# A change to a kernel

A Trainium2 kernel in raw Bass for eight cores. Each change is traced through the code before it is run; then its result is given, and at the end why.

## The inputs

From the reference program:

~~~python
D_MODEL = 1024
BATCH = 4
SEQ = 4096
DEPTH = 2
CHUNK = 64
CONV_WIDTH = 3
D_CONV = 1024
D_GMLP = 1024
GMLP_BLOCK = 128
N_GROUPS_GMLP = 8
D_POOL = 1024
POOL_WINDOWS = (2, 4, 8, 16)
POOL_GROUP = D_POOL // len(POOL_WINDOWS)
N_BRANCHES = 3
D_FF = 2816
D_IN = 3 * D_CONV + 2 * D_GMLP + D_POOL + N_BRANCHES * D_MODEL
ALPHA = (2 * DEPTH) ** 0.25
BETA = (8 * DEPTH) ** -0.25
LN_EPS = 1e-5
kernel_name = "hybrid_conv_gmlp_pool_deepnorm_adaln"
def setup_inputs(seed: int = 0) -> dict:
    key = jax.random.key(seed)
    ks = jax.random.split(key, 26)
    f32 = jnp.float32
    def nrm(k, shape, s):
        return jax.random.normal(k, shape, f32) * s
    L = DEPTH
    w_in_scale = D_MODEL ** -0.5
    return {
        "x": nrm(ks[0], (BATCH, SEQ, D_MODEL), 1.0),
        "c": nrm(ks[1], (BATCH, D_MODEL), 1.0),
        "w_ada": nrm(ks[2], (L, D_MODEL, 6 * D_MODEL), 0.5 * D_MODEL ** -0.5),
        "b_ada": nrm(ks[3], (L, 6 * D_MODEL), 0.02),
        "w_in": nrm(ks[4], (L, D_MODEL, D_IN), w_in_scale),
        "b_in": nrm(ks[5], (L, D_IN), 0.01),
        "conv_a": nrm(ks[6], (L, CONV_WIDTH, D_CONV), 0.5),
        "w_a_out": nrm(ks[7], (L, D_CONV, D_MODEL), D_CONV ** -0.5),
        "ln_v_g": 1.0 + nrm(ks[8], (L, D_GMLP), 0.02),
        "ln_v_b": nrm(ks[9], (L, D_GMLP), 0.02),
        "w_spatial": nrm(ks[10], (L, N_GROUPS_GMLP, GMLP_BLOCK, GMLP_BLOCK), 0.5 * GMLP_BLOCK ** -0.5),
        "b_spatial": 1.0 + nrm(ks[11], (L, N_GROUPS_GMLP, GMLP_BLOCK), 0.02),
        "w_b_out": nrm(ks[12], (L, D_GMLP, D_MODEL), D_GMLP ** -0.5),
        "w_pool": nrm(ks[13], (L, len(POOL_WINDOWS), POOL_GROUP, POOL_GROUP), POOL_GROUP ** -0.5),
        "pool_scale": 1.0 + nrm(ks[14], (L, D_POOL), 0.02),
        "w_o": nrm(ks[15], (L, D_MODEL, D_MODEL), BETA * D_MODEL ** -0.5),
        "ln1_g": 1.0 + nrm(ks[16], (L, D_MODEL), 0.02),
        "ln1_b": nrm(ks[17], (L, D_MODEL), 0.02),
        "w_up": nrm(ks[18], (L, D_MODEL, 2 * D_FF), w_in_scale),
        "b_up": nrm(ks[19], (L, 2 * D_FF), 0.01),
        "conv_ffn": nrm(ks[20], (L, CONV_WIDTH, D_FF), 0.5),
        "conv_ffn_b": nrm(ks[21], (L, D_FF), 0.01),
        "w_down": nrm(ks[22], (L, D_FF, D_MODEL), BETA * D_FF ** -0.5),
        "ln2_g": 1.0 + nrm(ks[23], (L, D_MODEL), 0.02),
        "ln2_b": nrm(ks[24], (L, D_MODEL), 0.02),
    }
~~~

## The kernel

This version passes the check below. Parts that the changes do not touch are left out, as marked.

~~~python
import numpy as np
from contextlib import ExitStack
import concourse.bass as bass
import concourse.mybir as mybir
from concourse.bass_utils import run_bass_kernel_spmd
F32 = mybir.dt.float32
BF16 = mybir.dt.bfloat16
AF = mybir.ActivationFunctionType
ALU = mybir.AluOpType
ESZ = {F32: 4, BF16: 2}
D = 1024
SEQ = 4096
NBATCH = 4
DEPTH = 2
DFF = 2816
NFC = DFF // 128
ALPHA = (2 * DEPTH) ** 0.25
EPS = 1e-5
POOL_W = (2, 4, 8, 16)
TT = 1152
TOK_IN = 2 * TT
TOK_OUT = 2048
LEAD = 16
ROWE = 1168
SEGE = 400
NW = 9
NROW = 5
NSEG = 8
NLN = 6
SLOT = 2048
V_BIN = 0
V_BADA = 72
V_CONVA = 120
V_LN1G = 144
V_LN1B = 152
V_LN2G = 160
V_LN2B = 168
V_BUP = 176
V_CONVF = 220
V_CONVFB = 286
V_LNVG = 308
V_LNVB = 316
NV = 324
# ... lines 44 to 46 left out
    def chunk(mat, cc, nk=8):
        for k in range(nk):
            blocks.append((mat, k, cc))
    def close():
        assert len(blocks) % 16 == 0
        for i in range(0, len(blocks), 16):
            plan.append(("B", blocks[i:i + 16]))
        del blocks[:]
# ... lines 55 to 84 left out
PLAN = slot_plan()
NPLAN = len(PLAN)
WHERE = {}
# ... lines 88 to 99 left out
    run = 1
# ... lines 101 to 112 left out
    if ap.tensor.name == "PS":
# ... lines 114 to 116 left out
    def __init__(self):
        self.tr = {}
# ... lines 119 to 154 left out
class Rec:
    def __init__(self, nc, es):
        self.nc = nc
        self.es = es
        self.engs = ["pe", "act", "dve", "pool", "sp"]
        self.sems = {}
        self.val = {}
        self.waited = {e: {} for e in self.engs}
        self.ops = {e: [] for e in self.engs}
        self.book = Book()
        self.pending = {e: ([], []) for e in self.engs}
        for e in self.engs:
            self.newsem(e)
    def newsem(self, name):
        self.sems[name] = self.es.enter_context(self.nc.semaphore("s_" + name))
        self.val[name] = 0
    def op(self, eng, fn, reads=(), writes=(), sem=None, inc=1, signal=True):
        rd = [spans(a) for a in reads]
        wr = [spans(a) for a in writes]
# ... lines 174 to 178 left out
        for s, v in need.items():
            if s == "pe" and eng == "pe":
                continue
            if self.waited[eng].get(s, 0) >= v:
                continue
            self.waited[eng][s] = v
# ... lines 185 to 200 left out
    def wait_all(self, eng, toks):
        waits = [(s, v) for s, v in toks if self.waited[eng].get(s, 0) < v]
        for s, v in waits:
            self.waited[eng][s] = v
        self.ops[eng].append((waits, None, None, 0))
    def replay(self, e, eng):
        for waits, fn, tok, inc in self.ops[eng]:
            for s, v in waits:
                e.wait_ge(self.sems[s], v)
            if fn is None:
                continue
            ins = fn(e)
            if tok is not None:
                ins.then_inc(self.sems[tok[0]], inc)
class Buf:
    def __init__(self, pool, dt):
        self.pool = pool
        self.dt = dt
        self.slot = None
        self.left = 0
        self.until = 0.0
    def base(self):
        ap = self.pool.aps[self.slot if self.slot is not None else 0]
        return ap if self.dt == F32 else ap.bitcast(self.dt)
    def __getitem__(self, key):
        return Ref(self, lambda b: b[key])
    def view(self, f):
        return Ref(self, f)
class Ref:
    def __init__(self, buf, f):
        self.buf = buf
        self.f = f
    def ap(self):
        return self.f(self.buf.base())
class Pool:
    def __init__(self, name, aps):
        self.name = name
        self.aps = aps
        self.free = [0.0] * len(aps)
        self.queue = []
        self.at = 0
def ap_of(x):
    return x.ap() if isinstance(x, Ref) else x
def where(x):
    name, iv = spans(ap_of(x))
    if isinstance(x, Ref):
        return ("buf", id(x.buf)), iv
    return name, iv
class Node:
    def __init__(self, eng, cost, emit, reads, writes, allocs, loose, dma):
        self.eng = eng
        self.cost = cost
        self.emit = emit
        self.reads = reads
        self.writes = writes
        self.allocs = allocs
        self.loose = loose
        self.dma = dma
        self.wait = 0
        self.nexts = []
        self.ready = 0.0
class Plan:
    def __init__(self):
        self.nodes = []
    def add(self, eng, cost, emit, reads=(), writes=(), allocs=(), loose=False, dma=0.0):
        n = Node(eng, cost, emit, list(reads), list(writes), list(allocs), loose, dma)
        for b in allocs:
            if not loose:
                b.pool.queue.append(b)
        self.nodes.append(n)
        return n
    def order(self):
        nodes = self.nodes
        book = Book()
        for i, n in enumerate(nodes):
            rd = [where(a) for a in n.reads]
            wr = [where(a) for a in n.writes]
            prev = {j for _, j in book.need(rd, wr) if j != i}
            prev |= {k for k, _ in book.need(rd, wr) if k != i}
            n.wait = len(prev)
            for j in prev:
                nodes[j].nexts.append(i)
            book.note(rd, wr, (i, i))
            bufs = {id(a.buf): a.buf for a in n.reads + n.writes if isinstance(a, Ref)}
            n.bufs = list(bufs.values())
            for b in n.bufs:
                b.left += 1
        engs = ["pe", "act", "dve", "pool", "sp"]
        clock = {e: 0.0 for e in engs}
        ready = {e: [] for e in engs}
        strict = [i for i, n in enumerate(nodes) if n.eng == "pe" and not n.loose]
        sat = 0
        line = 0.0
        for i, n in enumerate(nodes):
            if n.wait == 0:
                ready[n.eng].append(i)
        out = []
        while len(out) < len(nodes):
            best = None
            for e in engs:
                mine = None
                head = strict[sat] if sat < len(strict) else -1
                for i in ready[e]:
                    n = nodes[i]
                    if e == "pe" and not n.loose and i != head:
                        continue
                    t = max(n.ready, clock[e])
                    ok = all(b.slot is not None or b in n.allocs for b in n.bufs)
                    for b in n.allocs:
                        p = b.pool
                        if not n.loose and p.queue[p.at] is not b:
                            ok = False
                            break
                        t = max(t, min(p.free))
                    if not ok or t == float("inf"):
                        continue
                    key = (int(t * 8), i)
                    if mine is None or key < mine[0]:
                        mine = (key, t, i)
                if mine is not None and (best is None or mine[1] < best[1]):
                    best = mine
            assert best is not None, "no node can go: %d of %d" % (len(out), len(nodes))
            t, i = best[1], best[2]
            n = nodes[i]
            ready[n.eng].remove(i)
            if n.eng == "pe" and not n.loose:
                sat += 1
            for b in n.allocs:
                p = b.pool
                s = p.free.index(min(p.free))
                b.slot = s
                p.free[s] = float("inf")
                if not n.loose:
                    p.at += 1
            done = t + n.cost
            clock[n.eng] = done
            if n.dma:
                line = max(line, done) + n.dma
                done = line + 2.0
            for b in n.bufs:
                b.left -= 1
                b.until = max(b.until, done)
                if b.left == 0:
                    b.pool.free[b.slot] = b.until + 0.1
            for j in n.nexts:
                m = nodes[j]
                m.wait -= 1
                m.ready = max(m.ready, done + (0.0 if m.eng == n.eng else 0.12))
                if m.wait == 0:
                    ready[m.eng].append(j)
            out.append(n)
        return out
def thirds(lo, hi):
    n = hi - lo
    step = (-(-n // 3) + 1) // 2 * 2
    return [(lo, lo + step), (lo + step, lo + 2 * step), (lo + 2 * step, hi)]
def build_program():
    nc = bass.Bass("TRN2", target_bir_lowering=False)
    es = ExitStack()
    with es:
        def din(name, shape):
            return nc.dram_tensor(name, list(shape), F32, kind="ExternalInput").ap()
        xs = din("xs", [128, 8, TOK_IN])
        crow_d = din("crow", [128, D])
        mask_d = din("mask", [128, 1])
        corr_d = din("corr", [128, 4, 16])
        vecs_d = din("vecs", [128, DEPTH, NV])
        bv_d = din("bv", [DEPTH, 128, D])
        psc_d = din("psc", [DEPTH, 128, D])
        bsb_d = din("bsb", [DEPTH, 128, 8, 128])
        wsT_d = din("wsT", [128, DEPTH * 8 * 128])
        wpool_d = din("wpool", [DEPTH, 2, 128, D])
        wada_d = din("wada", [DEPTH, 48, 128, D])
        wstream = din("wstream", [DEPTH, NPLAN, 128, SLOT])
        y = nc.dram_tensor("y", [128, 8, TOK_OUT], F32, kind="ExternalOutput").ap()
        def sb(name, shape, dt):
            return es.enter_context(nc.sbuf_tensor(name, list(shape), dt))
        xT = sb("xT", [128, 8, TT], F32)
        hT = sb("hT", [128, 8, TT], BF16)
        big = sb("big", [128, 3 * 8 * TT], BF16)
        wsl = sb("wsl", [128, NW, SLOT // 2], F32)
        rows = sb("rows", [128, NROW, ROWE], F32)
        segs = sb("segs", [128, NSEG, SEGE], F32)
        lns = sb("lns", [128, NLN, SEGE], F32)
        vecs = sb("vecs_s", [128, DEPTH, NV], F32)
        ada = sb("ada", [128, DEPTH, 48], F32)
        der = sb("der", [128, DEPTH, 9, 8], F32)
        hb = sb("hb", [128, DEPTH, 24], F32)
        cvb = sb("cvb", [128, DEPTH, NFC], F32)
        mask = sb("mask_s", [128, 1], F32)
        corr = sb("corr_s", [128, 4, 16], F32)
        wsT = sb("wsT_s", [128, DEPTH, 8, 128], BF16)
        wpl = sb("wpl", [128, 8, 256], BF16)
        ones = sb("ones_s", [128, 128], BF16)
        prodcar = sb("prodcar", [128, DEPTH, 8, 2], F32)
        qcar = sb("qcar", [128, DEPTH, 8, LEAD], F32)
        afcar = sb("afcar", [128, DEPTH, NFC, 2], F32)
        stat = sb("stat", [128, 4, 16], F32)
        epsc = sb("epsc", [128, 1], F32)
        mhalf = sb("mhalf", [128, 1], F32)
        PS = es.enter_context(nc.psum_tensor("PS", [128, 8, 512], F32))
        preA = big[:, 0:8 * TT].rearrange("p (c t) -> p c t", c=8)
        preB = big[:, 8 * TT:16 * TT].rearrange("p (c t) -> p c t", c=8)
        tok = big[:, 16 * TT:16 * TT + 9 * D].rearrange("p (b f) -> p b f", b=9)
        mbf = big[:, 16 * TT:24 * TT].rearrange("p (c t) -> p c t", c=8)
        fT = big[:, 0:NFC * TT].rearrange("p (c t) -> p c t", c=NFC)
        p_ps = Pool("ps", [PS[:, i, :] for i in range(8)])
        p_w = Pool("w", [wsl[:, i, :] for i in range(NW)])
        p_row = Pool("row", [rows[:, i, :] for i in range(NROW)])
        p_seg = Pool("seg", [segs[:, i, :] for i in range(NSEG)])
        p_ln = Pool("ln", [lns[:, i, :] for i in range(NLN)])
        R = Rec(nc, es)
        P = Plan()
        for i in range(NW):
            R.newsem("w%d" % i)
        for i in range(NROW):
            R.newsem("r%d" % i)
        for n in ["x%d" % i for i in range(6)] + ["y%d" % i for i in range(3)]:
            R.newsem(n)
        def simple(eng, cost, call, reads, writes, allocs):
            def emit():
                R.op(eng, call, reads=[ap_of(a) for a in reads], writes=[ap_of(a) for a in writes])
            P.add(eng, cost, emit, reads, writes, allocs)
        def size(x):
            n = 1
            for _, c in ap_of(x).ap[1:]:
                n *= c
            return n
        def act(out, in_, func, bias=0.0, scale=1.0, new=()):
            rd = [in_] + [a for a in (bias, scale) if not isinstance(a, float)]
            simple("act", 0.22 + 0.00084 * size(in_),
                   lambda e: e.activation(out=ap_of(out), in_=ap_of(in_), func=func,
                                          bias=ap_of(bias) if not isinstance(bias, float) else bias,
                                          scale=ap_of(scale) if not isinstance(scale, float) else scale),
                   rd, [out], new)
        def vcost(n, rate=1.042):
            return 0.13 + 0.001 * rate * n
        def tt(out, a, b, op, new=(), eng="dve"):
            cost = vcost(size(a)) if eng == "dve" else 0.25 + 0.0022 * size(a)
            simple(eng, cost, lambda e: e.tensor_tensor(out=ap_of(out), in0=ap_of(a), in1=ap_of(b), op=op),
                   [a, b], [out], new)
        def ts(out, a, s1, op0, s2=None, op1=None, new=()):
            rd = [a] + [x for x in (s1, s2) if x is not None and not isinstance(x, float)]
            def call(e):
                v1 = ap_of(s1) if not isinstance(s1, float) else s1
                if op1 is None:
                    return e.tensor_scalar(out=ap_of(out), in0=ap_of(a), scalar1=v1, scalar2=None, op0=op0)
                v2 = ap_of(s2) if not isinstance(s2, float) else s2
                return e.tensor_scalar(out=ap_of(out), in0=ap_of(a), scalar1=v1, scalar2=v2, op0=op0, op1=op1)
            simple("dve", vcost(size(a), 0.8), call, rd, [out], new)
        def stt(out, a, s, b, op0, op1, new=()):
            rd = [a, b] + ([] if isinstance(s, float) else [s])
            simple("dve", vcost(size(a)),
                   lambda e: e.scalar_tensor_tensor(out=ap_of(out), in0=ap_of(a),
                                                    scalar=s if isinstance(s, float) else ap_of(s),
                                                    in1=ap_of(b), op0=op0, op1=op1),
                   rd, [out], new)
        def cp(out, a, new=()):
            simple("dve", vcost(size(a), 0.6), lambda e: e.tensor_copy(out=ap_of(out), in_=ap_of(a)), [a], [out], new)
        def mset(out, v):
            simple("dve", vcost(size(out)), lambda e: e.memset(ap_of(out), v), [], [out], ())
        def pe(mms, new=(), loose=False):
            def emit():
                for i, (o, l, r, st, sp_) in enumerate(mms):
                    oa, la, ra = ap_of(o), ap_of(l), ap_of(r)
                    R.op("pe", lambda e, oa=oa, la=la, ra=ra, st=st, sp_=sp_: e.matmul(oa, la, ra, start=st, stop=sp_),
                         reads=(la, ra), writes=(oa,), signal=i == len(mms) - 1)
            cost = sum(max(0.1, 0.0025 + size(m[2]) / 2400.0) for m in mms)
            outs = {id(m[0]): m[0] for m in mms}
            P.add("pe", cost, emit, [x for m in mms for x in (m[1], m[2])], list(outs.values()), new, loose)
        def dma(eng, out, in_, sem, nbytes, reads=(), writes=(), new=(), cost=None):
            def emit():
                name = sem() if callable(sem) else sem
                R.op(eng, lambda e: e.dma_start(out=ap_of(out), in_=ap_of(in_)),
                     reads=[ap_of(a) for a in reads], writes=[ap_of(a) for a in writes], sem=name, inc=16)
            P.add(eng, cost or (1.0 if eng == "pool" else 0.6), emit, reads, writes, new, dma=nbytes / 290e3)
        def V(l, col, n=1):
            return vecs[:, l, col:col + n]
        loaded = {}
        def slot_of(l, run, i):
            key = (l, run, i)
            if key not in loaded:
                b = Buf(p_w, BF16)
                loaded[key] = b
                dst = b[:, 0:SLOT]
                dma("pool", dst, wstream[l, i], lambda b=b: "w%d" % b.slot, 128 * SLOT * 4, writes=[dst], new=[b])
            return loaded[key]
        def blk(l, run, mat, k, cc):
            i, q = WHERE[(mat, k, cc)]
            return slot_of(l, run, i)[:, q * 128:(q + 1) * 128]
        def row_load(src, dt=F32):
            b = Buf(p_row, dt)
            dst = b[:, 0:D]
            dma("sp", dst, src, lambda b=b: "r%d" % b.slot, 128 * D * 4, writes=[dst], new=[b])
            return b
        def bank():
            return Buf(p_ps, F32)
        def seg(dt=F32):
            return Buf(p_seg, dt)
        def proj(l, run, mat, cc, src, lo, hi, nk=8):
            b = bank()
            o = b[:, 0:hi - lo]
            pe([(o, blk(l, run, mat, k, cc), src[:, k, lo:hi], k == 0, k == nk - 1) for k in range(nk)], new=[b])
            return o
        nconst = [0]
        def const(eng, out, in_, nbytes):
            name = "c%d" % nconst[0]
            nconst[0] += 1
            R.newsem(name)
            dma(eng, out, in_, name, nbytes, writes=[out])
        crow = Buf(p_row, F32)
        dma("sp", crow[:, 0:D], crow_d, lambda: "r%d" % crow.slot, 128 * D * 4, writes=[crow[:, 0:D]], new=[crow])
        const("sp", vecs[:], vecs_d, 128 * DEPTH * NV * 4)
        const("sp", mask[:], mask_d, 512)
        const("sp", corr[:].rearrange("p a b -> p (a b)"), corr_d.rearrange("p a b -> p (a b)"), 128 * 256)
        for l in range(DEPTH):
            const("pool", wsT[:, l].rearrange("p b c -> p (b c)"), wsT_d[:, l * 1024:(l + 1) * 1024], 128 * 4096)
        mset(ones[:], 1.0)
        mset(epsc[:], EPS)
        mset(mhalf[:], -0.5)
        for l in range(DEPTH):
            simple("dve", 0.6, lambda e, l=l: e.memset(wsT[64:128, l, :, 0:64], 0.0), [], [wsT[:, l, :, :]], ())
        act(crow[:, 0:D], crow[:, 0:D], AF.Silu)
        def ada_chunk(l, k):
            w = row_load(wada_d[l, k])
            o = ada[:, l, k:k + 1]
            tt(w[:, 0:D], w[:, 0:D], crow[:, 0:D], ALU.mult)
            simple("act", 1.2, lambda e: e.activation(out=ap_of(w[:, 0:D]), in_=ap_of(w[:, 0:D]), func=AF.Identity,
                                                      bias=0.0, scale=1.0, accum_out=o),
                   [w[:, 0:D]], [w[:, 0:D], o], ())
        def ada_bias(l, k0, n):
            tt(ada[:, l, k0:k0 + n], ada[:, l, k0:k0 + n], V(l, V_BADA + k0, n), ALU.add)
        def der_in1(l):
            ada_bias(l, 0, 16)
            sh1, sc1 = ada[:, l, 0:8], ada[:, l, 8:16]
            if l == 0:
                ts(der[:, l, 0, :], sc1, 1.0, ALU.add)
                cp(der[:, l, 1, :], sh1)
            else:
                stt(der[:, l, 0, :], sc1, 1.0, V(l - 1, V_LN2G, 8), ALU.add, ALU.mult)
                stt(der[:, l, 1, :], sc1, 1.0, V(l - 1, V_LN2B, 8), ALU.add, ALU.mult)
                tt(der[:, l, 1, :], der[:, l, 1, :], sh1, ALU.add)
        def der_gate1(l):
            ada_bias(l, 16, 8)
            ts(der[:, l, 8, :], ada[:, l, 16:24], 0.5, ALU.mult)
        def der_in2(l):
            ada_bias(l, 24, 16)
            sh2, sc2 = ada[:, l, 24:32], ada[:, l, 32:40]
            stt(der[:, l, 2, :], sc2, 1.0, V(l, V_LN1G, 8), ALU.add, ALU.mult)
            stt(der[:, l, 3, :], sc2, 1.0, V(l, V_LN1B, 8), ALU.add, ALU.mult)
            tt(der[:, l, 3, :], der[:, l, 3, :], sh2, ALU.add)
        def der_res(l):
            ts(der[:, l, 4, :], V(l, V_LN1G, 8), ALPHA, ALU.mult)
            ts(der[:, l, 5, :], V(l, V_LN1B, 8), ALPHA, ALU.mult)
            ts(der[:, l, 6, :], V(l, V_LN2G, 8), ALPHA, ALU.mult)
            ts(der[:, l, 7, :], V(l, V_LN2B, 8), ALPHA, ALU.mult)
            ts(hb[:, l, :], V(l, V_BIN + 48, 24), 0.5, ALU.mult)
            tt(cvb[:, l, :], V(l, V_CONVF + 2 * NFC, NFC), V(l, V_BUP, NFC), ALU.mult)
        todo = []
        def tick(n=1):
            for _ in range(n):
                if todo:
                    todo.pop(0)()
        def drain(mark=None):
            while todo and (mark is None or mark in todo):
                todo.pop(0)()
        class Norm:
            def __init__(self, lo, hi):
                self.lo, self.hi = lo, hi
                self.rs = self.rq = None
            def feed(self, j):
                lo, hi = self.lo, self.hi
                n = hi - lo
                r = xT[:, j, lo:hi]
                if j == 0:
                    return
                if j == 1:
                    self.rs, self.rq = Buf(p_ln, F32), Buf(p_ln, F32)
                    act(self.rq[:, 0:n], xT[:, 0, lo:hi], AF.Square, new=[self.rq])
                    tt(self.rs[:, 0:n], xT[:, 0, lo:hi], r, ALU.add, new=[self.rs])
                else:
                    out = hT[:, 0, lo:hi] if j == 7 else self.rs[:, 0:n]
                    tt(out, self.rs[:, 0:n], r, ALU.add)
                sq = seg()
                act(sq[:, 0:n], r, AF.Square, new=[sq])
                out = hT[:, 1, lo:hi] if j == 7 else self.rq[:, 0:n]
                tt(out, self.rq[:, 0:n], sq[:, 0:n], ALU.add)
            def finish(self, sc, sh):
                lo, hi = self.lo, self.hi
                n = hi - lo
                b1, b2 = bank(), bank()
                s1, s2 = b1[:, 0:n], b2[:, 0:n]
                pe([(s1, ones[:], hT[:, 0, lo:hi], True, True), (s2, ones[:], hT[:, 1, lo:hi], True, True)],
                   new=[b1, b2], loose=True)
                mean, rstd = self.rs[:, 0:n], self.rq[:, 0:n]
                ts(mean, s1, 1.0 / D, ALU.mult)
                tt(rstd, mean, mean, ALU.mult)
                stt(rstd, s2, 1.0 / D, rstd, ALU.mult, ALU.subtract)
                def emit():
                    a = ap_of(rstd)
                    R.op("act", lambda e: e.activation(out=a, in_=a, func=AF.Ln, bias=epsc[:, 0:1], scale=1.0),
                         reads=(a, epsc[:, 0:1]), writes=(a,))
                    R.op("act", lambda e: e.activation(out=a, in_=a, func=AF.Exp, bias=0.0, scale=-0.5),
                         reads=(a,), writes=(a,))
                P.add("act", 4.0, emit, [rstd, epsc[:, 0:1]], [rstd])
                for c in range(8):
                    r = xT[:, c, lo:hi]
                    tt(r, r, mean, ALU.subtract)
                    tt(r, r, rstd, ALU.mult)
                    if sc is not None:
                        act(hT[:, c, lo:hi], r, AF.Identity, bias=sh(c), scale=sc(c))
        def residual(c, lo, hi, sc, sh):
            act(xT[:, c, lo:hi], xT[:, c, lo:hi], AF.Identity, bias=sh, scale=sc)
        def mixing(l, run, c0, first):
            parts = thirds(c0, TT)
            at = lambda col: LEAD + col - c0
            mhi = 256
            prods = {}
            def mixA(c, s):
                lo, hi = parts[s]
                e0 = lo - 2 if first and s == 0 else lo
                n = hi - e0
                if s == 0:
                    prods[c] = Buf(p_row, F32)
                row = prods[c]
                new = [row] if s == 0 else []
                if s == 0 and not first:
                    cp(row[:, LEAD - 2:LEAD], prodcar[:, l, c, :], new=new)
                    new = []
                pzx = proj(l, run, "w_in", 16 + c, hT, e0, hi)
                pzc = proj(l, run, "w_in", 8 + c, hT, e0, hi)
                pzb = proj(l, run, "w_in", c, hT, lo, hi)
                zx = seg()
                act(zx[:, 0:n], pzx, AF.Identity, bias=V(l, V_BIN + 16 + c), new=[zx])
                stt(row[:, at(e0):at(hi)], pzc, V(l, V_BIN + 8 + c), zx[:, 0:n], ALU.add, ALU.mult, new=new)
                if first and e0 < mhi:
                    w = row[:, at(e0):at(min(mhi, hi))]
# ... lines 638 to 674 left out
            A = lambda c, s: (lambda: mixA(c, s))
            W = lambda b: (lambda: mixV(b))
# ... lines 677 to 734 left out
            for jp in range(4):
# ... lines 736 to 810 left out
                for c in (2 * jp, 2 * jp + 1):
                    for lo, hi in parts:
                        if l == 0:
                            residual(c, lo, hi, ALPHA, 0.0)
                        else:
                            residual(c, lo, hi, der[:, l - 1, 6, c:c + 1], der[:, l - 1, 7, c:c + 1])
            for s, (lo, hi) in enumerate(parts):
                nrm = Norm(lo, hi)
                for j in range(8):
                    po = proj(l, run, "w_o", j, mbf, lo, hi)
                    r = xT[:, j, lo:hi]
                    stt(r, po, der[:, l, 8, j:j + 1], r, ALU.mult, ALU.add)
                    nrm.feed(j)
                nrm.finish(lambda c: der[:, l, 2, c:c + 1], lambda c: der[:, l, 3, c:c + 1])
        def ffn(l, run, c0, first, last_out):
            parts = thirds(c0 - 2, TT) if first else thirds(c0, TT)
            if first:
                parts[0] = (c0, parts[0][1])
            at = lambda col: LEAD + col - c0
            rowsF = {}
            def upA(c, s):
                lo, hi = parts[s]
                e0 = lo - 2 if first and s == 0 else lo
                if s == 0:
                    rowsF[c] = Buf(p_row, F32)
                row = rowsF[c]
                new = [row] if s == 0 else []
                if s == 0 and not first:
                    cp(row[:, LEAD - 2:LEAD], afcar[:, l, c, :], new=new)
                    new = []
                pa = proj(l, run, "w_up", c, hT, e0, hi)
                act(row[:, at(e0):at(hi)], pa, AF.Identity, bias=V(l, V_BUP + c), new=new)
                if first and e0 < 256:
                    w = row[:, at(e0):at(min(256, hi))]
                    ts(w, w, mask[:, 0:1], ALU.mult)
                n = hi - lo
                cv = seg()
                act(cv[:, 0:n], row[:, at(lo):at(hi)], AF.Identity, bias=0.0, scale=V(l, V_CONVF + 2 * NFC + c), new=[cv])
                stt(cv[:, 0:n], row[:, at(lo) - 1:at(hi) - 1], V(l, V_CONVF + NFC + c), cv[:, 0:n], ALU.mult, ALU.add)
                stt(cv[:, 0:n], row[:, at(lo) - 2:at(hi) - 2], V(l, V_CONVF + c), cv[:, 0:n], ALU.mult, ALU.add)
                act(cv[:, 0:n], cv[:, 0:n], AF.Gelu_apprx_tanh, bias=V(l, V_CONVFB + c))
                if s == 2 and first:
                    cp(afcar[:, l, c, :], row[:, at(TT) - 2:at(TT)])
                return cv
            def upG(c, s, cv):
                lo, hi = parts[s]
                pg = proj(l, run, "w_up", NFC + c, hT, lo, hi)
                stt(fT[:, c, lo:hi], pg, V(l, V_BUP + NFC + c), cv[:, 0:hi - lo], ALU.add, ALU.mult)
            NB = 4
            order = [(c, s) for s in range(3) for c in range(NB)] + [(c, s) for c in range(NB, NFC) for s in range(3)]
            SK = 2
            held = []
            for i, (c, s) in enumerate(order):
# ... lines 864 to 866 left out
                if i % 3 == 2:
                    tick()
                if i >= 16 and (i - 16) % 6 == 0:
                    cc = (i - 16) // 6
                    if cc < 8:
                        for lo, hi in parts:
                            residual(cc, lo, hi, der[:, l, 4, cc:cc + 1], der[:, l, 5, cc:cc + 1])
            while held:
                upG(*held.pop(0))
            drain()
            def down(j, s, nrm):
                lo, hi = parts[s]
                po = proj(l, run, "w_down", j, fT, lo, hi, NFC)
                r = xT[:, j, lo:hi]
                stt(r, po, ada[:, l, 40 + j:41 + j], r, ALU.mult, ALU.add)
                nrm.feed(j)
            norms = [Norm(lo, hi) for lo, hi in parts]
            for j in range(4):
                for s in range(3):
                    down(j, s, norms[s])
            for s, (lo, hi) in enumerate(parts):
                for j in range(4, 8):
                    down(j, s, norms[s])
                if not last_out:
                    norms[s].finish(lambda c: der[:, l + 1, 0, c:c + 1], lambda c: der[:, l + 1, 1, c:c + 1])
                else:
                    norms[s].finish(None, None)
                    for c in range(8):
                        residual(c, lo, hi, V(l, V_LN2G + c), V(l, V_LN2B + c))
                    o0 = lo - 256 if run == 0 else lo + TT - 256
                    src = xT[:, :, lo:hi]
                    dma("sp", y[:, :, o0:o0 + hi - lo], src, "y%d" % s, 1024 * (hi - lo) * 4, reads=[src])
        def load_x(run):
            for s in range(3):
                lo, hi = s * 384, (s + 1) * 384
                dst = xT[:, :, lo:hi]
                dma("sp", dst, xs[:, :, run * TT + lo:run * TT + hi], "x%d" % (run * 3 + s), 1024 * 384 * 4, writes=[dst])
        def make_h0():
            for s in range(3):
                lo, hi = s * 384, (s + 1) * 384
                for c in range(8):
                    act(hT[:, c, lo:hi], xT[:, c, lo:hi], AF.Identity, bias=der[:, 0, 1, c:c + 1], scale=der[:, 0, 0, c:c + 1])
        for k in range(16):
            ada_chunk(0, k)
        load_x(0)
        der_in1(0)
        make_h0()
        for l in range(DEPTH):
            der_res(l)
        for k in range(16, 24):
            todo.append(lambda k=k: ada_chunk(0, k))
        todo.append(lambda: der_gate1(0))
        for k in range(24, 40):
            todo.append(lambda k=k: ada_chunk(0, k))
        todo.append(lambda: der_in2(0))
        for k in range(40, 48):
            todo.append(lambda k=k: ada_chunk(0, k))
        todo.append(lambda: ada_bias(0, 40, 8))
        for k in range(48):
            todo.append(lambda k=k: ada_chunk(1, k))
        todo.append(lambda: der_in1(1))
        todo.append(lambda: der_gate1(1))
        todo.append(lambda: der_in2(1))
        todo.append(lambda: ada_bias(1, 40, 8))
        mixing(0, 0, 126, True)
        ffn(0, 0, 128, True, False)
        mixing(1, 0, 254, True)
        ffn(1, 0, 256, True, True)
        load_x(1)
        make_h0()
        mixing(0, 1, 0, False)
        ffn(0, 1, 0, False, False)
        mixing(1, 1, 0, False)
        ffn(1, 1, 0, False, True)
        for n in P.order():
            n.emit()
        R.wait_all("sp", [("y%d" % s, R.val["y%d" % s]) for s in range(3)])
        with nc.Block() as block:
            @block.tensor
            def _(e):
                R.replay(e, "pe")
            @block.scalar
            def _(e):
                R.replay(e, "act")
            @block.vector
            def _(e):
                R.replay(e, "dve")
            @block.gpsimd
            def _(e):
                R.replay(e, "pool")
            @block.sync
            def _(e):
                R.replay(e, "sp")
    return nc
def _fm(v, nch):
    return np.ascontiguousarray(np.asarray(v, np.float32).reshape(nch, 128).T)
_CACHE = {}
def kernel(x, c, w_ada, b_ada, w_in, b_in, conv_a, w_a_out, ln_v_g, ln_v_b,
# ... lines 965 to 973 left out
    bsb = np.zeros((DEPTH, 128, 8, 128), np.float32)
    wsT = np.zeros((128, DEPTH, 8, 128), np.float32)
    wpool = np.zeros((DEPTH, 2, 128, D), np.float32)
    wada = np.zeros((DEPTH, 48, 128, D), np.float32)
    wstream = np.zeros((DEPTH, NPLAN, 128, SLOT), np.float32)
    for l in range(DEPTH):
        vecs[:, l, V_BIN:V_BIN + 72] = _fm(b_in[l], 72)
        vecs[:, l, V_BADA:V_BADA + 48] = _fm(b_ada[l], 48)
        vecs[:, l, V_CONVA:V_CONVA + 24] = np.concatenate([_fm(conv_a[l][k], 8) for k in range(3)], axis=1)
        vecs[:, l, V_LN1G:V_LN1G + 8] = _fm(ln1_g[l], 8)
        vecs[:, l, V_LN1B:V_LN1B + 8] = _fm(ln1_b[l], 8)
        vecs[:, l, V_LN2G:V_LN2G + 8] = _fm(ln2_g[l], 8)
        vecs[:, l, V_LN2B:V_LN2B + 8] = _fm(ln2_b[l], 8)
        vecs[:, l, V_BUP:V_BUP + 44] = _fm(b_up[l], 44)
        vecs[:, l, V_CONVF:V_CONVF + 66] = np.concatenate([_fm(conv_ffn[l][k], NFC) for k in range(3)], axis=1)
# ... lines 989 to 993 left out
        bsb[l] = np.asarray(b_spatial[l], np.float32)[None, :, :]
        wsT[:, l] = np.transpose(np.asarray(w_spatial[l], np.float32), (2, 0, 1))
        wp = np.asarray(w_pool[l], np.float32).reshape(8, 128, 256).transpose(1, 0, 2).reshape(128, 2, D)
        wpool[l] = wp.transpose(1, 0, 2)
        wada[l] = np.asarray(w_ada[l], np.float32).T.reshape(48, 128, D)
        for i, s in enumerate(PLAN):
            if s[0] == "B":
                for q, (mat, k, cc) in enumerate(s[1]):
                    wstream[l, i, :, q * 128:(q + 1) * 128] = mats[mat][l][k * 128:(k + 1) * 128, cc * 128:(cc + 1) * 128]
            else:
                _, hf, kh = s
                w = mats["w_in"][l][kh * 512:(kh + 1) * 512, 4096 + hf * 512:4096 + (hf + 1) * 512]
                wstream[l, i] = w.reshape(4, 128, 512).transpose(1, 0, 2).reshape(128, SLOT)
    wsT = np.ascontiguousarray(wsT.reshape(128, DEPTH * 8 * 128))
    shared = {"vecs": vecs, "bv": bv, "psc": psc, "bsb": bsb, "wsT": wsT, "wpool": wpool, "wada": wada, "wstream": wstream}
    in_maps = []
    for core in range(8):
# ... lines 1011 to 1017 left out
        m["xs"] = np.ascontiguousarray(xs.T.reshape(8, 128, TOK_IN).transpose(1, 0, 2))
        m["crow"] = np.ascontiguousarray(np.broadcast_to(c[b][None, :], (128, D)))
        m["mask"] = np.full((128, 1), float(half), np.float32)
        cr = np.ones((4, 16), np.float32)
        if half == 0:
            for i, w in enumerate(POOL_W):
                for t in range(16):
                    cr[i, t] = w / min(t + 1, w)
        m["corr"] = np.ascontiguousarray(np.broadcast_to(cr[None], (128, 4, 16)))
        in_maps.append(m)
# ... lines 1028 to 1031 left out
    for core in range(8):
# ... lines 1033 to 1036 left out
~~~

## The check

Each version is built for the chip and then run in the instruction-level simulator with its race detector on. The run must end, and the outputs must be finite and agree with the reference within bounds. A version can fail by a data race, a semaphore race, a deadlock, NaN or inf, wrong values, a read of memory that it has not written, or a refusal by the build. The simulator fills memory that was never written with NaN and refuses most reads of bytes that still belong to an earlier tile.

## Change 1, to the kernel above

~~~diff
--- before.py
+++ after.py
@@ -396,6 +396,7 @@
         qcar = sb("qcar", [128, DEPTH, 8, LEAD], F32)
         afcar = sb("afcar", [128, DEPTH, NFC, 2], F32)
         stat = sb("stat", [128, 4, 16], F32)
+        crow = sb("crow_s", [128, D], F32)
         epsc = sb("epsc", [128, 1], F32)
         mhalf = sb("mhalf", [128, 1], F32)
         PS = es.enter_context(nc.psum_tensor("PS", [128, 8, 512], F32))
@@ -483,7 +484,11 @@
                 b = Buf(p_w, BF16)
                 loaded[key] = b
                 dst = b[:, 0:SLOT]
-                dma("pool", dst, wstream[l, i], lambda b=b: "w%d" % b.slot, 128 * SLOT * 4, writes=[dst], new=[b])
+                after = []
+                if l == 0 and run == 0 and i >= 2:
+                    s = 0 if i < 5 else 2
+                    after = [xT[:, 0, s * 384:(s + 1) * 384]]
+                dma("pool", dst, wstream[l, i], lambda b=b: "w%d" % b.slot, 128 * SLOT * 4, reads=after, writes=[dst], new=[b])
             return loaded[key]
         def blk(l, run, mat, k, cc):
             i, q = WHERE[(mat, k, cc)]
@@ -508,38 +513,55 @@
             nconst[0] += 1
             R.newsem(name)
             dma(eng, out, in_, name, nbytes, writes=[out])
-        crow = Buf(p_row, F32)
-        dma("sp", crow[:, 0:D], crow_d, lambda: "r%d" % crow.slot, 128 * D * 4, writes=[crow[:, 0:D]], new=[crow])
+        const("sp", crow[:], crow_d, 128 * D * 4)
         const("sp", vecs[:], vecs_d, 128 * DEPTH * NV * 4)
-        const("sp", mask[:], mask_d, 512)
-        const("sp", corr[:].rearrange("p a b -> p (a b)"), corr_d.rearrange("p a b -> p (a b)"), 128 * 256)
-        for l in range(DEPTH):
-            const("pool", wsT[:, l].rearrange("p b c -> p (b c)"), wsT_d[:, l * 1024:(l + 1) * 1024], 128 * 4096)
         mset(ones[:], 1.0)
         mset(epsc[:], EPS)
         mset(mhalf[:], -0.5)
-        for l in range(DEPTH):
-            simple("dve", 0.6, lambda e, l=l: e.memset(wsT[64:128, l, :, 0:64], 0.0), [], [wsT[:, l, :, :]], ())
-        act(crow[:, 0:D], crow[:, 0:D], AF.Silu)
+        def load_wsT():
+            for l in range(DEPTH):
+                const("pool", wsT[:, l].rearrange("p b c -> p (b c)"), wsT_d[:, l * 1024:(l + 1) * 1024], 128 * 4096)
+            for l in range(DEPTH):
+                simple("dve", 0.6, lambda e, l=l: e.memset(wsT[64:128, l, :, 0:64], 0.0), [], [wsT[:, l, :, :]], ())
+        act(crow[:], crow[:], AF.Silu)
+        def ada_dot(l, k, w):
+            o = ada[:, l, k:k + 1]
+            tt(w, w, crow[:], ALU.mult)
+            simple("act", 1.25, lambda e: e.activation(out=ap_of(w), in_=ap_of(w), func=AF.Identity,
+                                                       bias=0.0, scale=1.0, accum_out=o),
+                   [w], [w, o], ())
         def ada_chunk(l, k):
-            w = row_load(wada_d[l, k])
-            o = ada[:, l, k:k + 1]
-            tt(w[:, 0:D], w[:, 0:D], crow[:, 0:D], ALU.mult)
-            simple("act", 1.2, lambda e: e.activation(out=ap_of(w[:, 0:D]), in_=ap_of(w[:, 0:D]), func=AF.Identity,
-                                                      bias=0.0, scale=1.0, accum_out=o),
-                   [w[:, 0:D]], [w[:, 0:D], o], ())
+            ada_dot(l, k, row_load(wada_d[l, k])[:, 0:D])
+        def ada_first():
+            got = {}
+            for i in range(16):
+                k = i // 2 + (8 if i % 2 == 0 else 0)
+                if i < 13:
+                    w = big[:, i * 2 * D:(i + 1) * 2 * D].bitcast(F32)
+                    const("sp", w, wada_d[0, k], 128 * D * 4)
+                else:
+                    w = row_load(wada_d[0, k])[:, 0:D]
+                got[k] = w
+            return got
+        def h0_first(got):
+            for c in range(8):
+                ada_dot(0, 8 + c, got[8 + c])
+                ada_dot(0, c, got[c])
+                stt(der[:, 0, 0, c:c + 1], ada[:, 0, 8 + c:9 + c], 1.0, V(0, V_BADA + 8 + c), ALU.add, ALU.add)
+                tt(der[:, 0, 1, c:c + 1], ada[:, 0, c:c + 1], V(0, V_BADA + c), ALU.add)
+                act(hT[:, c, 0:384], xT[:, c, 0:384], AF.Identity, bias=der[:, 0, 1, c:c + 1], scale=der[:, 0, 0, c:c + 1])
+            for s in range(1, 3):
+                for c in range(8):
+                    act(hT[:, c, s * 384:(s + 1) * 384], xT[:, c, s * 384:(s + 1) * 384], AF.Identity,
+                        bias=der[:, 0, 1, c:c + 1], scale=der[:, 0, 0, c:c + 1])
         def ada_bias(l, k0, n):
             tt(ada[:, l, k0:k0 + n], ada[:, l, k0:k0 + n], V(l, V_BADA + k0, n), ALU.add)
         def der_in1(l):
             ada_bias(l, 0, 16)
             sh1, sc1 = ada[:, l, 0:8], ada[:, l, 8:16]
-            if l == 0:
-                ts(der[:, l, 0, :], sc1, 1.0, ALU.add)
-                cp(der[:, l, 1, :], sh1)
-            else:
-                stt(der[:, l, 0, :], sc1, 1.0, V(l - 1, V_LN2G, 8), ALU.add, ALU.mult)
-                stt(der[:, l, 1, :], sc1, 1.0, V(l - 1, V_LN2B, 8), ALU.add, ALU.mult)
-                tt(der[:, l, 1, :], der[:, l, 1, :], sh1, ALU.add)
+            stt(der[:, l, 0, :], sc1, 1.0, V(l - 1, V_LN2G, 8), ALU.add, ALU.mult)
+            stt(der[:, l, 1, :], sc1, 1.0, V(l - 1, V_LN2B, 8), ALU.add, ALU.mult)
+            tt(der[:, l, 1, :], der[:, l, 1, :], sh1, ALU.add)
         def der_gate1(l):
             ada_bias(l, 16, 8)
             ts(der[:, l, 8, :], ada[:, l, 16:24], 0.5, ALU.mult)
@@ -906,30 +928,30 @@
                 lo, hi = s * 384, (s + 1) * 384
                 for c in range(8):
                     act(hT[:, c, lo:hi], xT[:, c, lo:hi], AF.Identity, bias=der[:, 0, 1, c:c + 1], scale=der[:, 0, 0, c:c + 1])
-        for k in range(16):
-            ada_chunk(0, k)
+        first_ada = ada_first()
         load_x(0)
-        der_in1(0)
-        make_h0()
+        const("sp", mask[:], mask_d, 512)
+        const("sp", corr[:].rearrange("p a b -> p (a b)"), corr_d.rearrange("p a b -> p (a b)"), 128 * 256)
+        h0_first(first_ada)
         for l in range(DEPTH):
             der_res(l)
-        for k in range(16, 24):
-            todo.append(lambda k=k: ada_chunk(0, k))
-        todo.append(lambda: der_gate1(0))
-        for k in range(24, 40):
-            todo.append(lambda k=k: ada_chunk(0, k))
-        todo.append(lambda: der_in2(0))
-        for k in range(40, 48):
-            todo.append(lambda k=k: ada_chunk(0, k))
-        todo.append(lambda: ada_bias(0, 40, 8))
-        for k in range(48):
-            todo.append(lambda k=k: ada_chunk(1, k))
-        todo.append(lambda: der_in1(1))
-        todo.append(lambda: der_gate1(1))
-        todo.append(lambda: der_in2(1))
-        todo.append(lambda: ada_bias(1, 40, 8))
+        load_wsT()
+        idle = lambda: None
+        def spread(items, rest):
+            for f in items:
+                todo.append(f)
+                todo.extend([idle] * rest)
+        C = lambda l, k: (lambda: ada_chunk(l, k))
+        spread([C(0, k) for k in range(16, 24)] + [lambda: der_gate1(0)] + [C(0, k) for k in range(24, 40)] + [lambda: der_in2(0)], 0)
+        spread([C(0, k) for k in range(40, 48)] + [lambda: ada_bias(0, 40, 8)], 1)
+        late = [C(1, k) for k in range(16)] + [lambda: der_in1(1)]
+        last = [C(1, k) for k in range(16, 24)] + [lambda: der_gate1(1)] + [C(1, k) for k in range(24, 40)] + [lambda: der_in2(1)]
+        last += [C(1, k) for k in range(40, 48)] + [lambda: ada_bias(1, 40, 8)]
         mixing(0, 0, 126, True)
+        drain()
+        spread(late, 0)
         ffn(0, 0, 128, True, False)
+        spread(last, 0)
         mixing(1, 0, 254, True)
         ffn(1, 0, 256, True, True)
         load_x(1)
~~~

### Trace

1. The hunks, in order.
- H1: `crow` becomes its own SBUF tensor, [128, 1024] fp32.
- H2: weight loads of `l == 0, run == 0, i >= 2` gain a declared read of `xT[:, 0, 0:384]` (i < 5) or `xT[:, 0, 768:1152]`.
- H3: `crow` loads through `const`; the `wsT` loads and memsets move into `load_wsT`.
- H4: `ada_dot`, `ada_first` (13 rows staged in `big`, 3 in `p_row`) and `h0_first` are new; `der_in1` loses its `l == 0` branch.
- H5: the `mask` and `corr` loads move; `todo` is filled in three stages, with a `drain()` after the first `mixing`.

Not printed: the `tick` calls inside `mixing`, `spans`, `need`, `note`, `slot_plan` and part of `Rec.op`.

2. SBUF bytes per partition. Does H1 fit?
- xT 36864, hT 18432, big 55296, wsl 9×4096 = 36864, rows 5×4672 = 23360, segs 12800, lns 9600. Sum 193216.
- vecs 2592, ada 384, der 576, hb 192, cvb 176, mask 4, corr 256, wsT 4096, wpl 4096, ones 256, prodcar 128, qcar 1024, afcar 352, stat 256, epsc 4, mhalf 4. Sum 14396.
- Old total 207612; with `crow`, 211708.
- The Trainium skill, "SBUF — State Buffer", gives about 208 KiB usable, about 212,800 bytes. The margin is about 1,100 bytes. Padding each of the 24 tensors by under 32 bytes costs at most 744, so it fits unless the padding is coarser.

3. Semaphores. Five engines, 9 `w`, 5 `r`, 6 `x` and 3 `y` make 28. The `const` calls add crow, vecs, 13 staged rows, mask, corr and 2 wsT, which is 19. That is 47 printed of 256. Each `const` has its own semaphore with one increment of 16, so no wait can be met by another transfer.

4. `ada_first` by hand. `k = i // 2 + (8 if i % 2 == 0 else 0)`: i=0 gives 8, i=1 gives 0, i=12 gives 14, i=13 gives 6, i=14 gives 15, i=15 gives 7. All of 0..15 appear once. Slice i covers bf16 elements 2048i to 2048(i+1); i=12 ends at 26624 of 27648. Byte offsets are multiples of 4096, so the fp32 view [128, 1024] is aligned and matches `wada_d[0, k]` with no cast on the SP queue. Rows k = 6, 15, 7 take 3 of 5 `p_row` slots and are released by `ada_dot` at c = 6 and 7. Those nodes need only `crow` and the row, so later row allocations cannot block them.

5. Are the staged rows in `big` overwritten while in use? `preA`, `preB`, `tok` and `fT` alias the same bytes as bf16. The staged rows are declared as `writes=[out]` in `const`, and as `[w], [w, o]` in `ada_dot`, all on tensor `big`. The conversion from an fp32 view to byte spans is in `spans`, not printed; `ESZ` holds both sizes. A data chain helps independently. Writes to `big` in `mixing` follow projections over all eight `hT` chunks. Chunk c needs `der[:, 0, 0:2, c]`, which needs `o` from the last instruction touching rows c and 8+c. That chain orders the staged accesses before such writes.

6. `h0_first` values. The `stt` gives (ada + 1.0) + b_ada, equal to the old bias followed by +1. The `tt` gives ada + b_ada. `ada[:, 0, 0:16]` now stays unbiased; its printed readers are only these two lines, since `der_in1` is called only with 1. `make_h0()` for run 1 reads `der[:, 0, 0:2]`, which nothing rewrites. The operands are [128, 1] SBUF slices starting at partition 0, legal on VectorE. `accum_out=o` is declared among the writes, so the read of `ada` on VectorE waits for ScalarE. All 8 chunks × 1152 columns of `hT` are written.

7. H2. Does the declared read close a cycle? The load waits for `x0` or `x2`, which depend on nothing. Later writers of those `xT` bytes wait for the weight load, which needs a free `p_w` slot. A slot is requested in program order by `slot_of`, so the writer is tied only to loads requested before it.
- In `mixing`, `residual` on chunk 0 needs earlier loads; their slots are freed by strict matmuls that stand earlier in program order and do not need the residual. Loose users, if any, are in lines not printed.
- A load requested after a writer now waits for that writer instead: `w_o` slots wait for the residual, `w_up` slots for `Norm.finish`.
- `finish` uses a loose matmul with `new=[b1, b2]`, which bypasses the bank queue and needs only two free banks. The last `w_o` projections free theirs through `stt`, which needs no later load.
- In `ffn`, the residual of chunk 0 at i = 16 waits for loads requested so far. The slots that they take are freed by strict matmuls that stand earlier in program order, and `held` keeps only `seg` buffers. Held `cv` buffers are freed by `upG`; the residual allocates no `seg`, so it runs.
- `w_down` loads requested inside `down(0, 0)` precede `stt(r, ...)`. Loads for j ≥ 1 wait for that `stt`, which needs only projection 0. For i ≥ 5 the range 768:1152 meets part 2 (parts near 470 and 812) and part 1. `down(0,1)` and `down(0,2)` reuse the j = 0 slots.

No cycle appears; only prefetch is lost. The transfer does not touch `xT`, so no race is added.

8. H3 and the moved loads. `mask`, `corr` and `wsT` are still added before `mixing(0, 0, ...)`, so their writes precede their readers in program order. The memset declares `wsT[:, l, :, :]` as written and follows the load.

9. `todo` order, layer 0. The prefix is the same as before: 8 chunks, `der_gate1(0)` at position 9, 16 chunks, `der_in2(0)` at position 26, with `rest` 0. The readers `der[:, l, 8]` and `der[:, l, 2:4]` are added at the end of `mixing`. With an identical prefix, any count of ticks pops the same first 26 entries at the same points. The tail has idle entries, but `ada_bias(0, 40, 8)` is added at the latest by `drain()`, before `ffn` reads `ada[:, 0, 40 + j]`.

10. Layer 1. `late` is emptied at the latest by the `drain()` in `ffn`, before `finish` reads `der[:, 1, 0:2]`. `last` is new territory: previously all of it was added by the end of `ffn(0, 0)`, now it depends on ticks in `mixing(1, 0, 254, True)`. It needs 9 pops before the `w_o` loop and 26 before the first `finish`. `todo` is empty when `last` is spread, and its prefix has the same positions as layer 0. The same function must deliver 26 pops for layer 0 in the passing version, because no other printed call pops entries in between. Any remainder is drained in `ffn(1, 0)` before `down` reads `ada[:, 1, 40 + j]`. A tick count depending on `l` would be in unprinted lines.

11. Row pool. `crow` no longer holds a slot, so five are free instead of four. The `ada_chunk` rows in `mixing(1, 0)` interleave as they did in `mixing(0, 0)` and are released by two instructions that wait on no other pool.

12. Weighing. No fault is shown by printed lines. The residual risks, in order met: the SBUF margin of about 1,100 bytes at build, a scheduling stall from H2, and the tick count for `last`. The riskiest new access is the fp32 staging in `big`, closed by `writes=[out]` and the chain through `bias=der[:, 0, 1, c:c + 1]`. The version is forecast to pass.

Verdict before the run: it passes the check (chance of passing: 72 in 100).

### Result

The version failed with a data race.

~~~text
PsumBankConflict: PSUM bank conflict (core 0): DVE READ(PS) and the earlier Activation READ(PS) both use PSUM bank 0, partitions 0-31, and nothing orders them: the earlier instruction is Activation instruction #1523 and engine DVE is only synchronized with Activation instructions through #1519.
Prior Instruction I-21681 : ACT Activation out=[dt.float32@rows_set+784:[[5840, 128], [1, 384]]] in=[dt.float32@PS_set:[[4096, 128], [1, 384]], dt.float32@vecs_s_set+176:[[648, 128], [1, 1]], 1, 0] func=ActivationFunctionType.Identity  update:S[s_act]++1
Current Instruction I-29005 : DVE TensorScalarPtr out=[dt.bfloat16@big_set+2304:[[27648, 128], [1, 384]]] in=[dt.float32@PS_set:[[4096, 128], [1, 384]], dt.float32@vecs_s_set+200:[[648, 128], [1, 1]], dt.float32@segs_set+1600:[[3200, 128], [1, 384]]] op0=AluOpType.add reverse0=False op1=AluOpType.mult reverse1=False apply_transpose=False is_tensor_scalar_addr=False is_scalar_tensor_tensor=True is_tensor_tensor_scan=False negate_second_output=False  update:S[s_dve]++1
~~~

## Trying a fix

Row offset 784 and vecs offset 176 name the ACT read in upA(0, 2) of ffn(0, 1); big offset 2304 and vecs offset 200 name the DVE read in upG(2, 0). Both hold PS bank 0. Norm.finish allocates b1 and b2 in one node, but Plan.order tests `min(p.free)` separately for each. With one bank free both tests pass; the second `index(min(p.free))` then sees only infinities and returns slot 0, still occupied. Releasing either tenant frees bank 0 for a third, so two reads follow with no matmul between them. The fault is older; the change's new nodes, costs and dependencies likely moved the schedule into it, though no single line is shown to do so. Repair must require as many free slots as allocations, here for every pool.

~~~diff
--- before.py
+++ after.py
@@ -312,5 +312,5 @@
                             ok = False
                             break
-                        t = max(t, min(p.free))
+                        t = max(t, sorted(p.free)[sum(a.pool is p for a in n.allocs) - 1])
                     if not ok or t == float("inf"):
                         continue
~~~

For finish the second-smallest free time is infinite until two banks are free, so the node waits and slot 0 is never shared. Single allocations keep their old test. No memory or semaphore is added. The new risk is a planning stall if bank readers need the delayed norm; printed readers of earlier parts do not. The run had reached ffn(0, 1), past the layer 1 tick risk, so a pass is likely, with later hidden faults remaining possible. Chance of passing: 88 in 100.

The patched version passed the check.

The pass confirms that asking for two free banks ends the conflict; no run recorded the planner's assignments, and the patched version was not run on a chip. It is a cure that keeps all of the change and gives up only an earlier planned start of `finish` with one bank free. A strict node taking two slots of one pool would still fail at `p.queue[p.at] is not b`; no printed node does.

## Why change 1 failed

The rule that decides the case is that a slot may have one owner at a time. `Rec` orders accesses by memory, but it cannot restore an ownership that `order()` has already given away. The passing kernel has the same allocation lines; only a plan that did not produce this overlap protected it.

The Trainium skill, "PSUM — Partial Sum Buffer", agrees with the detector: overlapping ScalarE and VectorE reads of one bank and quadrant raise `PSUM_COLLISION`. By the code, `pg` would also be overwritten unread, so a chip would compute wrong values (not run).

The trace in hindsight. Step 7 stood at the place and passed it: "`finish` uses a loose matmul with `new=[b1, b2]`, which bypasses the bank queue and needs only two free banks." It assumed that `order()` waits for two banks and asked only whether they would come free. Running the printed loop `for b in n.allocs` by hand with one finite entry in `p.free` would have shown otherwise. No step asked whether moving loads and `ada_chunk` calls alters the planned times, and with them the bank assignments, including those in run 1. The two checks together would have shown a possible double allocation of bank 0; whether it fires depends on the whole plan, part of which is left out.

Step 12's "No fault is shown by printed lines" is false, because both of these allocation loops and `new=[b1, b2]` are printed. Step 7's "so no race is added" covers only the bytes of `xT`; it does not cover the bank assignments that the added waits may move. The patched version keeps those waits and passes.

Step 7's "parts near 470 and 812" should read 468 and 810: `thirds(126, TT)` steps by 342. Its "Loads for j ≥ 1 wait for that `stt`" is false as well: the `stt` of `down(0, 0)` writes columns 128 to 467, and a load with i ≥ 5 declares a read of columns 768 to 1151. Those loads wait for the `stt` of `down(0, 1)` and of `down(0, 2)`. The byte and semaphore counts of steps 2 and 3 recount correctly.

To carry over. When a change shifts timing in a kernel whose own planner assigns PSUM banks, run the allocator by hand for a node that takes two slots of one pool while only one is free. An earlier pass under a different plan does not cover that case.
